# A change to a kernel

A Trainium2 kernel in raw Bass. Each change is traced through the code before it is run; then its result is given, and at the end why.

## The inputs

From the reference program:

~~~python
D_MODEL = 1024
BATCH = 1
SEQ = 512
DEPTH = 2
HEAD_DIM = 64
H_A = D_MODEL // HEAD_DIM
KV_A = 4
G_A = H_A // KV_A
WINDOW_A = 128
BLOCK_A = 128
H_B = D_MODEL // HEAD_DIM
DILATED_GROUPS = ((128, 1), (512, 4), (2048, 16))
N_GROUPS_B = len(DILATED_GROUPS)
BLOCK_B = 64
D_FF = -(-8 * D_MODEL // (3 * 256)) * 256
RMS_EPS = 1e-6
NEG = -1e30
DEPTH_2 = 1
CTX_LEN = 256
GRID_W = 64
H_M = 8
D_HM = 64
W_M = H_M * D_HM
H_R = 8
D_HR = 64
W_R = H_R * D_HR
MIX_W = W_M + W_R
W_LORA = 64
A_LORA = 64
G_LORA = 128
CONV_K = 3
CONV_CH = 2 * W_M + 3 * W_R
SECTION_WIDTHS = (W_M, W_M, W_R, W_R, W_R, W_M, W_M, 4 * H_M, W_LORA, W_LORA, A_LORA, G_LORA)
IN_COLS = sum(SECTION_WIDTHS)
SPLIT_POINTS = tuple(int(v) for v in np.cumsum(SECTION_WIDTHS)[:-1])
CHUNK = 64
N_GROUPS = 4
E_PER_GROUP = 8
N_EXPERTS = N_GROUPS * E_PER_GROUP
TOP_K_IN_GROUP = 2
D_EXPERT = 512
MOE_BLOCK = 256
ALPHA = (2.0 * DEPTH_2) ** 0.25
BETA = (8.0 * DEPTH_2) ** -0.25
DECAY_SCALE = math.exp(-0.5)
def setup_inputs(seed=0):
    out = dict(first_inputs(seed))
    for name, value in second_inputs(seed + 1).items():
        if name != "x":
            out[name + "_2"] = value
    return out
def setup_inputs(seed=0):
    import zlib
    import numpy as np
    out = dict(_drawn_inputs(seed))
    spreads = {}
    factors = {'norm_mix': 3.337,
     'sink_a': 21.344,
     'ctx_2': 3.955,
     'c_ctx_2': 3.542,
     'm_bias_i_2': 14.157,
     'm_bias_f_2': 2.698,
     'm_norm_w_2': 4.641,
     'r_kk_2': 138.409,
     'r_ka_2': 3.158,
     'r_norm_w_2': 4.119,
     'r_norm_b_2': 19.394,
     'ln2_b_2': 2.823,
     'rt_g_b_2': 19.681,
     'rt_e_b_2': 14.563}
    for name, (base, spread) in spreads.items():
        noise = np.random.default_rng([zlib.crc32(name.encode()), seed]).standard_normal(out[name].shape)
        drawn = base * np.exp(spread * noise) if base else spread * noise
        out[name] = jnp.asarray(drawn.astype(out[name].dtype))
    for name, factor in factors.items():
        out[name] = (out[name] * factor).astype(out[name].dtype)
    return out
~~~

## The kernel

This version passes the check below. Parts that the changes do not touch are left out, as marked.

~~~python
from contextlib import ExitStack
import numpy as np
import concourse.bass as bass
from concourse import mybir
F32 = mybir.dt.float32
F32R = mybir.dt.float32r
U32 = mybir.dt.uint32
ALU = mybir.AluOpType
ACT = mybir.ActivationFunctionType
AX = mybir.AxisListType
P = 128
D = 1024
DC = D // P
# ... lines 14 to 18 left out
FC = D_FF // P
BLOCKS = 16
UNIT = BLOCKS * P
RING = 4
EPS = 1e-6
FAR = 1e33
U_QKV_A = 12 * DC // BLOCKS
# ... lines 26 to 31 left out
class Weights:
    def __init__(self, ring, stream, loaded, used, hi_ready, lo_ready, units):
        self.ring, self.stream, self.loaded, self.used, self.units = ring, stream, loaded, used, units
        self.hi_ready, self.lo_ready = hi_ready, lo_ready
        self.at, self.split, self.whole_units = 0, 0, 0
# ... lines 37 to 40 left out
    def write_hi(self, act, j, i):
        n = self.at + i
        act.wait_ge(self.loaded[n % RING], 16 * (j + (n // RING + 1)))
        if n >= 2:
            act.wait_ge(self.used, j * RING + (n - 1))
        act.copy(self.hi[n % 2][:, :], self.ring[n % RING][:, :]).then_inc(self.hi_ready, 1)
    def write_lo(self, pool, j, i):
        n = self.at + i
        pool.wait_ge(self.hi_ready, j * RING + (self.split_at(n) + 1))
        pool.tensor_tensor(self.lo[n % RING][:, :], self.ring[n % RING][:, :],
                           self.hi[n % 2][:, :].bitcast(F32), ALU.subtract).then_inc(self.lo_ready, 1)
    def split_at(self, n):
        return n - self.whole_units
    def end(self, units, ahead=0):
        self.at += units
        self.split = ahead
# ... lines 57 to 62 stand in the diff
    def feed(self, sp, units, ahead=RING, first=0, rounds=0, between=None):
        def one(j, i):
            n = self.at + i
            sp.wait_ge(self.used, j * RING + (n + 1))
            sp.dma_start(self.ring[n % RING][:, :], self.stream[j * RING + (n + RING)]).then_inc(
                self.loaded[n % RING], 16)
        last = max(0, min(units - RING + ahead, self.units - RING - self.at))
        whole = last // RING
# ... lines 71 to 90 left out
def product(pe, dst, a, b, start, stop):
    pe.matmul(dst, a[0], b[0], start=start, stop=False)
    pe.matmul(dst, a[0], b[1], start=False, stop=False)
    return pe.matmul(dst, a[1], b[0], start=False, stop=stop)
class Core:
    def __init__(self, nc):
        self.nc, self.retired = nc, []
    def semaphores(self, name, names):
        fresh = [self.nc.alloc_semaphore(f"{name}_{n}") for n in names]
# ... lines 100 to 103 left out
class Normed:
    NAMES = ("h_hi_ready", "h_lo_ready", "summed", "mean_ready", "root_ready", "rstd_ready", "turned", "columns_ready")
    def __init__(self, ctx, nc, c, x, h, gain, name, columns=0, fresh=False):
        self.c, self.x, self.h, self.gain, self.columns, self.fresh = c, x, h, gain, columns, fresh
        self.squares = ctx.enter_context(nc.sbuf_tensor(f"{name}_squares", [P, 2, T], F32)) if fresh else None
# ... lines 109 to 123 left out
    def root(self, act):
        act.wait_ge(self.mean_ready, 1)
        act.activation(self.c.rstd[:, :], self.c.rstd[:, :], ACT.Sqrt).then_inc(self.root_ready, 1)
    def vector(self, dve, between=None):
# ... lines 128 to 140 left out
        dve.reciprocal(c.rstd[:, :], c.rstd[:, :]).then_inc(self.rstd_ready, 1)
# ... lines 142 to 150 left out
    def mean(self, dve):
        dve.wait_ge(self.summed, 1)
        dve.tensor_scalar(self.c.rstd[:, :], self.c.bank[5], 1.0 / D, EPS, ALU.mult, ALU.add).then_inc(self.mean_ready, 1)
# ... lines 154 to 157 left out
    def turn(self, pe):
        pe.wait_ge(self.rstd_ready, 1)
        for n in range(self.columns):
            for t in range(TT):
                tokens = self.c.rstd[:, t * P:(t + 1) * P] if n == 0 else self.c.rstd[:, :].rearrange("p (i r) -> p r i", r=4)[:, t, :]
                m = pe.transpose(self.c.bank[6 + n][:, t * P:(t + 1) * P], tokens, self.c.ident[:, :])
# ... lines 164 to 181 left out
def ffn_stage(nc, c, w, h, x, gain, name, next_gain=None, ahead=1, rows=()):
    with ExitStack() as ctx:
        def sb(n, shape, dt=F32):
            return ctx.enter_context(nc.sbuf_tensor(f"{name}_{n}", shape, dt))
# ... lines 186 to 194 left out
        bank = c.bank
        units = U_GATE_UP + U_DOWN
        with nc.Block() as block:
# ... lines 198 to 212 left out
            def _(pe):
                def gate_up(first, j, i):
                    unit = w.parts(pe, j, first + i)
                    if first + i >= 2:
                        pe.wait_ge(whole_ready, j * RING + (first + i - 1))
                    for half in range(2):
# ... lines 219 to 224 left out
                        m.then_inc((gate_done, w.used)[half], 1)
# ... lines 226 to 230 left out
                for m_ in range(DC):
                    if m_ >= 2:
                        pe.wait_ge(added, m_ - 1)
                    for k in range(FC):
                        b = m_ * FC + k
                        if b % BLOCKS == 0:
                            unit = w.parts(pe, 0, FC + b // BLOCKS)
# ... lines 238 to 242 left out
                        if b % BLOCKS == BLOCKS - 1:
                            m.then_inc(w.used, 1)
# ... lines 245 to 252 left out
            def _(act):
# ... lines 254 to 257 left out
                def one(j, i):
# ... lines 259 to 262 left out
                    act.copy(hidden[0][:, j * RING + i, :], whole[:, i % 2, :]).then_inc(hidden_hi_ready, 1)
# ... lines 264 to 273 left out
            def _(dve):
                normed.vector(dve)
                def one(j, i):
                    dve.wait_ge(gate_done, j * RING + (i + 1))
                    dve.tensor_tensor(silu[:, i % 2, :], bank[2 * (i % 2)][:, :], c.rstd[:, :], ALU.mult).then_inc(gated, 1)
                    dve.wait_ge(w.used, j * RING + (w.at + i + 1))
                    dve.tensor_tensor(whole[:, i % 2, :], bank[2 * (i % 2) + 1][:, :], c.rstd[:, :], ALU.mult).then_inc(up_ready, 1)
# ... lines 281 to 287 left out
                for m_ in range(DC):
                    if m_ < DC - 1:
                        dve.wait_ge(down_done, m_ + 1)
                    else:
                        dve.wait_ge(w.used, w.at + units)
# ... lines 293 to 306 left out
class ContextNorm:
# ... lines 308 to 310 left out
        self.c, self.src, self.parts, self.rows, self.scale, self.shift, self.kept = c, src, parts, rows, scale, shift, kept
# ... lines 312 to 315 left out
    def store(self, sp):
        sp.wait_ge(self.hi_ready, DC)
        sp.dma_start(self.kept[0], self.parts[0][:, :, :].bitcast(F32)).then_inc(self.stored, 16)
# ... lines 319 to 335 left out
    def scale_rows(self, dve):
# ... lines 337 to 342 left out
        for k in range(DC):
            dve.tensor_tensor(self.src[:, k, :], self.src[:, k, :], self.rows[:, 1, :], ALU.mult).then_inc(self.scaled, 1)
    def low(self, dve):
        for k in range(DC):
            dve.wait_ge(self.hi_ready, k + 1)
            dve.tensor_tensor(self.parts[1][:, k, :], self.src[:, k, :], self.parts[0][:, k, :].bitcast(F32), ALU.subtract).then_inc(self.lo_ready, 1)
    def square(self, act):
        for k in range(DC):
            act.wait_ge(self.centered, k + 1)
            act.activation(self.squares[:, k, :], self.src[:, k, :], ACT.Square).then_inc(self.squared, 1)
# ... lines 353 to 355 left out
    def place(self, act):
        for k in range(DC):
            act.wait_ge(self.scaled, k + 1)
            act.activation(self.src[:, k, :], self.src[:, k, :], ACT.Identity, bias=self.shift(k), scale=self.scale(k)).then_inc(self.placed, 1)
# ... lines 360 to 362 left out
    def high(self, act, k):
        act.wait_ge(self.placed, k + 1)
        act.copy(self.parts[0][:, k, :], self.src[:, k, :]).then_inc(self.hi_ready, 1)
def out_stage(nc, c, w, o, parts, x, name, kept=None, context=None):
    BANKS = 7 if context else 8
    with ExitStack() as ctx:
# ... lines 369 to 371 left out
        bank = c.bank
        if context:
            context.use(more)
        with nc.Block() as block:
# ... lines 376 to 392 left out
            def _(act):
                for k in range(DC):
                    act.copy(parts[0][:, k, :], o[:, k, :]).then_inc(o_hi_ready, 1)
# ... lines 396 to 410 left out
            def _(pe):
                for m_ in range(DC):
                    if m_ % 2 == 0:
                        unit = w.parts(pe, 0, m_ // 2)
# ... lines 415 to 422 left out
                    m.then_inc((chunk_done, w.used)[m_ % 2], 1)
# ... lines 424 to 428 left out
            def _(dve):
                for k in range(DC):
                    dve.wait_ge(o_hi_ready, k + 1)
                    dve.tensor_tensor(parts[1][:, k, :], o[:, k, :], parts[0][:, k, :].bitcast(F32), ALU.subtract).then_inc(o_ready, 1)
# ... lines 433 to 436 left out
                for m_ in range(DC):
                    if m_ % 2 == 0:
                        dve.wait_ge(chunk_done, m_ // 2 + 1)
                    else:
                        dve.wait_ge(w.used, w.at + m_ // 2 + 1)
# ... lines 442 to 450 left out
def project_a_stage(nc, c, w, h, x, x_of, ident, gain, q, k_, v, scale, constants):
    KVC = 2
    bank = c.bank
    with ExitStack() as ctx:
        normed = Normed(ctx, nc, c, x, h, gain, "proj_a", columns=1, fresh=True)
        fresh = c.semaphores("proj_a", normed.names() + ("chunk_done", "copied", "v_done", "v_copied", "scale_loaded",
                                                        "constants_loaded"))
        chunk_done, copied, v_done, v_copied, scale_loaded, constants_loaded = normed.use(fresh)
        with nc.Block() as block:
            @block.sync
            def _(sp):
# ... lines 462 to 464 left out
                sp.dma_start(c.ident[:, :], ident).then_inc(c.ident_loaded, 16)
# ... lines 466 to 477 left out
            def _(pe):
                for n in range(WARM_UP):
                    pe.matmul(bank[7][:, 0:P], c.ones[:, :], c.ones[:, :], start=True, stop=True)
                for m_ in range(DC + KVC):
                    if m_ % 2 == 0:
                        unit = w.parts(pe, 0, m_ // 2)
# ... lines 484 to 488 left out
                    if m_ >= 4:
                        pe.wait_ge(copied, m_ - 3)
# ... lines 491 to 496 left out
                    m.then_inc((chunk_done, w.used)[m_ % 2], 1)
                unit = w.parts(pe, 0, U_QKV_A - 1)
                pe.wait_ge(normed.columns_ready, 1)
                for t in range(TT):
                    for k in range(DC):
                        m = product(pe, bank[4 + t][:, 0:2 * P], [part[:, k, t * P:(t + 1) * P] for part in h],
                                    [part[:, 2 * k * P:2 * (k + 1) * P] for part in unit], k == 0, k == DC - 1)
                    m.then_inc(v_done if t < TT - 1 else w.used, 1)
            @block.scalar
            def _(act):
                w.write_hi(act, 0, 0)
# ... lines 508 to 510 left out
                w.write_hi(act, 0, 1)
# ... lines 512 to 514 left out
                for n in range(2, U_QKV_A):
                    w.write_hi(act, 0, n)
            @block.vector
            def _(dve):
# ... lines 519 to 521 left out
                for m_ in range(DC + KVC):
# ... lines 523 to 526 left out
                    else:
                        dve.wait_ge(w.used, w.at + m_ // 2 + 1)
                    if m_ < DC:
                        dve.scalar_tensor_tensor(out=q[:, m_, :], in0=bank[m_ % 4][:, :], scalar=scale[0][:, m_:m_ + 1], in1=c.rstd[:, :],
                                                 op0=ALU.mult, op1=ALU.mult).then_inc(copied, 1)
                    else:
                        dve.tensor_tensor(k_[:, m_ - DC, :], bank[m_ % 4][:, :], c.rstd[:, :], ALU.mult).then_inc(copied, 1)
                for t in range(TT):
                    if t < TT - 1:
                        dve.wait_ge(v_done, t + 1)
                    else:
                        dve.wait_ge(w.used, w.at + U_QKV_A)
# ... lines 539 to 542 left out
class Modulation:
    NAMES = ("cleared", "spread_ready", "pick_ready", "rows_turned", "strips_added", "mod_ready", "mod1_ready")
    def __init__(self, ctx, nc, c, w, cond, bias, mod, mod1):
        def sb(n, shape):
            return ctx.enter_context(nc.sbuf_tensor(f"ada_{n}", shape, F32))
# ... lines 548 to 558 left out
    def tensor(self, pe, n):
# ... lines 560 to 563 left out
        unit = self.w.arrived(pe, 0, n)
        for q in range(ADA_TILES):
            m = pe.matmul(self.c.bank[7][q * ADA_WIDE:(q + 1) * ADA_WIDE, :], self.spread[:, n % 2 * ADA_TILES + q, :], unit[:, q * T:(q + 1) * T],
                          start=(n % 2 == 0), stop=(n % 2 == 1))
        m.then_inc(self.w.used, 1)
# ... lines 569 to 575 left out
    def prepare(self, dve):
        dve.memset(self.spread[:, :, :], 0.0).then_inc(self.cleared, 1)
        dve.tensor_reduce(self.pick[:, :], self.c.ident[:, :].rearrange("p (n q) -> p q n", q=ADA_WIDE), AX.X, ALU.add).then_inc(self.pick_ready, 1)
    def turn(self, dve, g):
        dve.wait_ge(self.w.used, self.w.at + 2 * g + 2)
# ... lines 581 to 587 left out
class PairItem:
    def __init__(self, heads, slopes, dist, scores, values, out):
        self.heads, self.slopes, self.dist, self.scores, self.values, self.out = heads, slopes, dist, scores, values, out
        self.keys = dist.shape[-1]
def attention_stage(nc, c, w, items, name, sink, project=None, modulation=None):
    N = len(items)
    WIDE = max(i.keys for i in items)
    DEEP = 2 if WIDE <= T else 1
    LAG = 2
    SB = LAG + 1
    HALVES = range(2)
    with ExitStack() as ctx:
        def sb(n, shape):
            return ctx.enter_context(nc.sbuf_tensor(f"{name}_{n}", shape, F32))
        prob = sb("prob", [P, SB, 2, WIDE])
        probT = sb("probT", [P, 2, WIDE])
        top, negtop, den, sunk, total, rden = (sb(n, [P, N, 2]) for n in ("top", "negtop", "den", "sunk", "total", "rden"))
        (scores_done, biased, negtop_ready, sink_shifted, prob_ready, sunk_ready, total_ready, rden_ready, prob_scaled,
         turned, probT_ready, out_done, out_copied, pair_chunk_done, pair_chunk_copied, *more) = c.semaphores(name, (
             "scores_done", "biased", "negtop_ready", "sink_shifted", "prob_ready", "sunk_ready", "total_ready",
             "rden_ready", "prob_scaled", "turned", "probT_ready", "out_done", "out_copied", "pair_chunk_done",
             "pair_chunk_copied") + (Modulation.NAMES if modulation else ()))
        if modulation:
            modulation.use(more)
            w.whole_units += U_ADA
        O = c.bank[6]
        per = project.chunks if project else 0
        pairs = project.pairs if project else 0
# ... lines 616 to 623 stand in the diff
            pair, j = i // in_pair + 1, i % in_pair
            at = [n for n in range(per) if n * in_pair // per == j]
            return [(pair, n) for n in at] if pair < pairs else []
        def unit_of(pair, j):
            n = (pair * per + j) // 2 + 1
            return n if j % 2 == 0 and n < project.units else None
        with nc.Block() as block:
            if project:
                @block.sync
                def _(sp):
                    w.feed(sp, project.units)
# ... lines 635 to 638 left out
            if project:
                @block.gpsimd
                def _(pool):
                    for n in range(w.split, project.units + 1):
                        w.write_lo(pool, 0, n)
            if modulation:
                @block.gpsimd
                def _(pool):
# ... lines 647 to 670 stand in the diff
                    pe.wait_ge(probT_ready, 2 * i + 2)
                    if i >= 1:
                        pe.wait_ge(out_copied, i)
                    n = it.keys // P
                    for t in range(n):
                        for half in HALVES:
                            m = pe.matmul(O[half * DH:(half + 1) * DH, 0:P], it.values[half][t], probT[:, half, t * P:(t + 1) * P],
                                          start=(t == 0), stop=(t == n - 1))
                    m.then_inc(out_done, 1)
                for j in range(per):
                    pair_chunk(0, j)
                for i in range(N + LAG + 1):
# ... lines 683 to 707 stand in the diff
                    modulation.add_strips(pe)
            @block.vector
            def _(dve):
                def scale_of(i):
                    dve.wait_ge(prob_ready, 2 * i + 2)
                    if sink is not None:
                        dve.wait_ge(sunk_ready, i + 1)
                        dve.tensor_tensor(total[:, i, :], den[:, i, :], sunk[:, i, :], ALU.add).then_inc(total_ready, 1)
                        dve.wait_ge(total_ready, i + 1)
                    src = den if sink is None else total
                    dve.reciprocal(rden[:, i, :], src[:, i, :]).then_inc(rden_ready, 1)
                    dve.wait_ge(rden_ready, i + 1)
                    keys = items[i].keys
                    for half in HALVES:
                        dve.tensor_scalar(prob[:, i % SB, half, 0:keys], prob[:, i % SB, half, 0:keys], rden[:, i, half:half + 1], None,
                                          ALU.mult).then_inc(prob_scaled, 1)
                def copy_out(i):
                    dve.wait_ge(out_done, i + 1)
                    dve.tensor_copy(items[i].out, O[:, 0:P]).then_inc(out_copied, 1)
                if modulation:
                    modulation.prepare(dve)
                for j in range(per):
                    project.copy(dve, w, 0, j, pair_chunk_done, pair_chunk_copied)
                for i in range(N + LAG + 1):
                    if i < N:
                        it = items[i]
                        dve.wait_ge(scores_done, i + 1)
                        if i >= SB:
                            dve.wait_ge(turned, 2 * (i - SB) + 2)
                        for half in HALVES:
                            dve.tensor_tensor_reduce(prob[:, i % SB, half, 0:it.keys], S(i, half)[:, 0:it.keys], it.dist, -it.slopes[half],
                                                     -3e38, ALU.add, ALU.max, top[:, i, half:half + 1]).then_inc(biased, 1)
                        dve.wait_ge(biased, 2 * i + 2)
                        dve.tensor_scalar(negtop[:, i, :], top[:, i, :], -1.0, None, ALU.mult).then_inc(negtop_ready, 1)
                        if sink is not None:
# ... lines 743 to 753 stand in the diff
                            if n % 2 == 1:
                                modulation.turn(dve, n // 2)
                if modulation:
# ... lines 757 to 762 stand in the diff
                    w.write_hi(act, 0, j // 2 + 1)
                for i in range(N + LAG):
                    if i < N:
                        it = items[i]
                        act.wait_ge(negtop_ready, i + 1)
                        for half in HALVES:
                            act.activation(prob[:, i % SB, half, 0:it.keys], prob[:, i % SB, half, 0:it.keys], ACT.Exp,
                                           bias=negtop[:, i, half:half + 1], accum_out=den[:, i, half:half + 1]).then_inc(prob_ready, 1)
# ... lines 771 to 788 stand in the diff
def attention_a_items(q, k_, v, dist, o):
    items = []
    for m in range(DC):
        heads = [m // 4 * 8 + m % 4 + 4 * half for half in range(2)]
        kvs = [m // 4 * 2 + half for half in range(2)]
        rows = [slice(half * DH, (half + 1) * DH) for half in range(2)]
        for b in range(TT):
            first, last = max(0, b - 1), min(TT, b + 2)
            off = (first - b + 1) * P
            keys = (last - first) * P
            items.append(PairItem(heads, [slopes()[h] for h in heads], dist[:, off:off + keys],
# ... lines 800 to 802 left out
    return items
def attention_b_items(qk, v, dist, o):
    items = []
    for m in range(DC):
# ... lines 807 to 809 left out
        buf = qk[m % 2]
        for r in range(TT):
            tile = slice(r * P, (r + 1) * P)
            items.append(PairItem(heads, [slopes()[h] for h in heads],
                                  dist[:, r, :],
                                  [[(buf[s, 0, tile], buf[s, 1, :], 0) for s in rows],
                                   [(buf[s, 2, tile], buf[s, 3, tile], T) for s in rows],
                                   [(buf[s, 4, tile], buf[s, 5, tile], T + P) for s in rows]],
                                  [[v[:, 0, t, at] for t in range(TT)] + [v[:, 1, r, at], v[:, 2, r, at]] for at in cols],
                                  o[:, m, :].rearrange("p (i r) -> p r i", r=4)[:, r, :]))
    return items
class ProjectB:
# ... lines 822 to 834 stand in the diff
        if j % 2 == 0:
            eng.scalar_tensor_tensor(out=dst, in0=src, scalar=self.scale[:, pair:pair + 1], in1=rstd, op0=ALU.mult, op1=ALU.mult).then_inc(copied, 1)
        else:
            eng.tensor_tensor(dst, src, rstd, ALU.mult).then_inc(copied, 1)
def values_b_stage(nc, c, w, h, x, gain, v, dist, constants):
    with ExitStack() as ctx:
        normed = Normed(ctx, nc, c, x, h, gain, "v_b", columns=2)
        whole_dist = ctx.enter_context(nc.sbuf_tensor("whole_dist", [P, TT, T + 2 * P], F32))
# ... lines 843 to 846 left out
        with nc.Block() as block:
# ... lines 848 to 859 left out
            def _(pe):
                normed.tensor(pe)
                for n in range(6):
# ... lines 863 to 869 left out
                    for k in range(DC):
                        if k % 4 == 0:
                            unit = w.parts(pe, 0, 2 * n + k // 4)
                        if n == 0:
                            pe.wait_ge(normed.h_lo_ready, k + 1)
                        for t in range(TT):
                            rows = [part[:, k, t * P:(t + 1) * P] if g == 0 else part[:, k, :].rearrange("p (i r) -> p r i", r=4)[:, t, :]
                                    for part in h]
                            m = product(pe, c.bank[n % 2 * 4 + t][:, :], rows, [part[:, k % 4 * T:(k % 4 + 1) * T] for part in unit],
                                        k == 0, k == DC - 1)
                        if k % 4 == 3:
                            m.then_inc(w.used, 1)
            @block.scalar
            def _(act):
                for k in range(DC):
                    normed.scalar(act, k)
                w.write_hi(act, 0, 1)
                normed.root(act)
                for n in range(6):
                    w.write_hi(act, 0, 2 * n + 2)
                    if n < 5:
                        w.write_hi(act, 0, 2 * n + 3)
                    if n == 0:
                        act.wait_ge(normed.columns_ready, 2)
                    act.wait_ge(w.used, w.at + 2 * n + 2)
# ... lines 895 to 897 left out
                    if n == 2:
                        act.wait_ge(dist_loaded, 16)
                        act.copy(dist[0], whole_dist[:, :, :]).then_inc(dist_ready, 1)
            @block.vector
            def _(dve):
                normed.vector(dve)
                for n in range(6):
                    dve.wait_ge(w.used, w.at + 2 * n + 2)
# ... lines 906 to 912 left out
CTX = 256
TA = CTX + T
# ... lines 915 to 917 left out
CONV_CHUNKS = 5 * MC
# ... lines 919 to 924 left out
U_IN_COLUMNS = 14
U_OUT2 = DC * DC // BLOCKS
E_GROUPS, E_EACH = 4, 8
EXPERTS = E_GROUPS * E_EACH
# ... lines 929 to 932 left out
class Entry:
# ... lines 934 to 957 left out
    def scalar(self, act):
# ... lines 959 to 967 left out
        for k in range(DC):
# ... lines 969 to 971 left out
            act.copy(self.h[0][k][:, CTX:TA], self.z[:, k, :]).then_inc(self.h_hi_ready, 1)
# ... lines 973 to 1011 left out
    def step(ins, wait=True):
# ... lines 1013 to 1019 left out
class Gates:
# ... lines 1021 to 1079 left out
    def tensor(self, pe, c):
        pe.wait_ge(self.post_ready, 3)
        pe.wait_ge(self.pre_ready, 1)
        for n in range(3 * TAT):
            a, t = n // TAT, n % TAT
            pe.matmul(c.bank[6 + n // 9][:, n % 9 * GR:(n % 9 + 1) * GR], self.g.rows[a][0:GR, t * P:(t + 1) * P],
                      c.ident[0:GR, 0:GR], start=True, stop=True).then_inc(self.turned, 1)
def project_in_stage(nc, c, w, h, u, pads, entry, gates, constants):
    items = [("conv", m) for m in range(CONV_CHUNKS)] + [("lw", 0), ("la", 0), ("lg", 0), ("li", 0), ("lf", 0)]
# ... lines 1089 to 1092 left out
    chunk_done, copied, convolved, v_copied_act, v_copied_dve, silu_done, ones_written, constants_loaded, *rest = c.semaphores(
# ... lines 1094 to 1100 left out
    def complete(eng, n):
        if ends[n]:
            eng.wait_ge(w.used, w.at + chunk_of[n] // 2 + 1)
# ... lines 1104 to 1109 left out
    with nc.Block() as block:
# ... lines 1111 to 1126 left out
        def _(pe):
            entry.tensor(pe)
            for n, (kind, m) in enumerate(items):
                q = chunk_of[n]
                if kind != "lf" and q % 2 == 0:
                    unit = w.parts(pe, 0, q // 2)
# ... lines 1133 to 1135 left out
                wide = P // 2 if kind in ("la", "li", "lf") else P
                parts = [(lat(n), slice(CTX, TA))] + ([(con(n), slice(0, CTX))] if kind not in ("mo", "lg") else [])
# ... lines 1138 to 1148 left out
            for k in range(DC):
                if k % 4 == 0:
                    unit = w.parts(pe, 0, U_IN_COLUMNS + k // 4)
# ... lines 1152 to 1158 left out
        def _(act):
# ... lines 1160 to 1167 left out
            for n, (kind, m) in enumerate(items):
# ... lines 1169 to 1187 left out
                elif kind in ("li", "lf"):
                    dst, b = (u.li, u.bias[0:64, 0:1]) if kind == "li" else (u.lf, u.bias[0:64, 1:2])
# ... lines 1190 to 1266 left out
def mlstm_stage(nc, c, u, g, hsum):
    with ExitStack() as ctx:
        def sb(n, shape):
            return ctx.enter_context(nc.sbuf_tensor(f"ml_{n}", shape, F32))
# ... lines 1271 to 1285 left out
        with nc.Block() as block:
            @block.tensor
            def _(pe):
# ... lines 1289 to 1295 left out
                def scores(n):
# ... lines 1297 to 1428 left out
LEVELS = 7
def rwkv_prepare_stage(nc, c, u, r, f, rates_of, mask_loads):
    N = 2 * MC
    RB = 2
    with ExitStack() as ctx:
        def sb(n, shape):
            return ctx.enter_context(nc.sbuf_tensor(f"rp_{n}", shape, F32))
# ... lines 1436 to 1464 left out
        def halves(x):
            return x.rearrange("p (h j) t -> p h j t", h=2)
        def sums(i):
            return c.wide[i % 2][:, :].rearrange("p (h x) -> p h x", h=2)[:, :, 0:3 * (P + 2)].rearrange("p h (j t) -> p h j t", t=P + 2)
        with nc.Block() as block:
# ... lines 1470 to 1645 left out
            def _(dve):
# ... lines 1647 to 1651 left out
                def keys(m):
# ... lines 1653 to 1714 left out
def rwkv_stage(nc, c, r, f, masks, hsum, mixed, mo, room):
    with ExitStack() as ctx:
        def sb(n, shape, dt=F32):
            return ctx.enter_context(nc.sbuf_tensor(f"rw_{n}", shape, dt))
        both = range(2)
# ... lines 1720 to 1727 left out
        S, S2 = [sb(f"S{d}", [P, MC, DH]) for d in both], [sb(f"S2{d}", [P, MC, DH]) for d in both]
# ... lines 1729 to 1739 left out
        QB, XB, XTB = c.bank[0], c.bank[1], c.bank[2:4]
        side = [c.bank[4:6], c.bank[6:8]]
        half = [slice(0, DH), slice(DH, P)]
# ... lines 1743 to 1745 left out
        def place(h):
# ... lines 1747 to 1757 left out
        with nc.Block() as block:
# ... lines 1759 to 1800 left out
            def _(pe):
# ... lines 1802 to 1829 left out
                def q_step(p, k, d, g):
# ... lines 1831 to 1838 left out
                    for e in range(4):
                        h = 4 * g + e
                        dst = QB[:, e * DH:(e + 1) * DH]
# ... lines 1842 to 1994 left out
            def _(dve):
# ... lines 1996 to 2027 left out
                def finish(p, d):
# ... lines 2029 to 2031 left out
                    if t >= 2:
                        dve.wait_ge(y_done[d], sum(q >= 2 for q in ORDER[d][:p + 1]))
                        y, part = mixed[:, MC:, (t - 2) * P:(t - 1) * P], side[d][0].rearrange("p (m t) -> p m t", t=P)
# ... lines 2035 to 2143 left out
class HeadNorm:
    NAMES = ("hn_heads_ready", "hn_summed", "hn_centered", "hn_squared", "hn_square_summed", "hn_var_ready", "hn_root_ready", "hn_rstd_ready",
             "hn_gain_ready", "hn_spread", "hn_shift_ready", "hn_scaled", "hn_gained", "hn_mixed_ready", "x_back")
    def __init__(self, ctx, nc, c, mixed, g, bonus):
# ... lines 2148 to 2150 left out
        self.rstd = ctx.enter_context(nc.sbuf_tensor("hn_rstd", [P, T], F32))
# ... lines 2152 to 2213 left out
        self.parts, self.stats, self.rstd, self.eps = sb("norm_parts", [P, 2, 6]), sb("norm_stats", [P, steps, 2]), sb("norm_rstd", [P, steps]), sb("norm_eps", [P, 1])
# ... lines 2215 to 2233 left out
def route_stage(nc, c, w, o, x, kept, g, bonus, rows, hT, consts, loads, route, tokens):
    NR = E_GROUPS + EXPERTS
    rt, rt_bias, iota, earlier, pairs = consts
    with ExitStack() as ctx:
        def sb(n, shape, dt=F32):
            return ctx.enter_context(nc.sbuf_tensor(f"rt_{n}", shape, dt))
# ... lines 2240 to 2259 left out
        before, total = counts[:, 0:TT * EXPERTS], counts[:, TT * EXPERTS:]
        logits, SLOTS_AT = c.bank[2][:, 0:TT * NR], c.bank[1][:, 0:2 * P]
        TURN = c.wide[0], c.wide[2]
        with nc.Block() as block:
# ... lines 2264 to 2278 left out
            def _(pe):
                def tile(t, halves, first_k, last_k):
                    for k in range(first_k, last_k):
                        if k >= MC:
                            pe.wait_ge(head.mixed_ready, k - MC + 1)
                        unit = w.arrived(pe, 0, k // 2)
# ... lines 2285 to 2483 left out
def experts_stage(nc, c, w, route, tokens, pair_rows, rows_of, rows_loaded):
    ALL = U_EXPERT * EXPERTS
    base = w.at
    with ExitStack() as ctx:
        def sb(n, shape, dt=F32):
            return ctx.enter_context(nc.sbuf_tensor(f"ex_{n}", shape, dt))
# ... lines 2490 to 2511 left out
        with nc.Block() as block:
# ... lines 2513 to 2607 left out
            def _(act):
                act.wait_ge(blank_ready, 1)
                act.activation(begun[:, 0:1], blank[:, :], ACT.Silu).then_inc(low_read, 1)
                def hi(e, at):
# ... lines 2612 to 2652 left out
            def _(dve):
                dve.memset(begun[:, 1:2], 0.0).then_inc(high_read, 1)
                def lo(e, at):
# ... lines 2656 to 2696 left out
def tail_stage(nc, c, route, pair_rows, rows, rows_loaded, out):
    with ExitStack() as ctx:
        def sb(n, shape):
            return ctx.enter_context(nc.sbuf_tensor(f"tail_{n}", shape, F32))
        both, x = sb("both", [P, TT, 2, D]), route.normed
# ... lines 2702 to 2748 left out
def second_block(nc, c, w, a, x, mod, mod1, mod_rows, ctx_parts, out, upto, dump):
    with ExitStack() as block_ctx:
        def sb(n, shape, dt=F32):
            return block_ctx.enter_context(nc.sbuf_tensor(n, shape, dt))
# ... lines 2753 to 2760 left out
        def at(part, which=0, plus=False):
            return lambda k: (mod1 if plus else mod)[:, part * DC + k, which:which + 1]
        with ExitStack() as mixer_ctx:
            def sm(n, shape, dt=F32):
                return mixer_ctx.enter_context(nc.sbuf_tensor(n, shape, dt))
# ... lines 2766 to 2779 left out
            with ExitStack() as in_ctx:
                def si(n, shape, dt=F32):
                    return in_ctx.enter_context(nc.sbuf_tensor(n, shape, dt))
# ... lines 2783 to 2785 left out
                with ExitStack() as m_ctx:
                    def smm(n, shape, dt=F32):
                        return m_ctx.enter_context(nc.sbuf_tensor(n, shape, dt))
# ... lines 2789 to 2793 left out
                    with ExitStack() as p_ctx:
                        def sp_(n, shape, dt=F32):
                            return p_ctx.enter_context(nc.sbuf_tensor(n, shape, dt))
# ... lines 2797 to 2826 left out
                masks, wide = Bag(), 2 * 4 * P + 2 * (LEVELS - 1) * DH + DH
# ... lines 2828 to 2857 left out
    at = 0
    for n, wide in names:
# ... lines 2860 to 2866 left out
def first_block(nc, c, w, a, x, mod, mod1, mod_rows, ctx_parts, upto, dump):
    with ExitStack() as first:
        h = tuple(first.enter_context(nc.sbuf_tensor(n, [P, DC, T], F32R)) for n in ("h_hi", "h_lo"))
        w.hi = [first.enter_context(nc.sbuf_tensor(f"unit_hi{i}", [P, UNIT], F32R)) for i in range(2)]
        c.rstd, c.squares = (first.enter_context(nc.sbuf_tensor(n, [P, T], F32)) for n in ("rstd", "squares"))
        c.rstd_columns = first.enter_context(nc.sbuf_tensor("rstd_columns", [P, 2, TT], F32))
        with ExitStack() as layer:
            def sl(n, shape):
                return layer.enter_context(nc.sbuf_tensor(n, shape, F32))
# ... lines 2876 to 2884 left out
            parts = [layer.enter_context(nc.sbuf_tensor(f"ctx_{n}", [P, DC, CTX], F32R)) for n in ("hi", "lo")]
# ... lines 2886 to 2895 left out
        with ExitStack() as layer:
            def sl(n, shape, dt=F32):
                return layer.enter_context(nc.sbuf_tensor(n, shape, dt))
            v = sl("v_b", [P, 3, TT, D])
            kept, o = nc.dram_tensor("x_kept", [P, DC, T], F32, kind="Internal").ap(), x
            qk = [sl(f"qk{i}", [P, 6, T]) for i in range(2)]
# ... lines 2902 to 2912 left out
def program(nc, a, out, upto=99, dump=None):
    with ExitStack() as ctx:
        def sb(n, shape, dt=F32):
            return ctx.enter_context(nc.sbuf_tensor(n, shape, dt))
        c = Core(nc)
        ring, lo = [], []
# ... lines 2919 to 2923 left out
        c.wide = [ctx.enter_context(nc.psum_tensor(f"wide{i}", [P, 1024], F32)) for i in range(4)]
        c.bank = [c.wide[i // 2][:, i % 2 * 512:(i % 2 + 1) * 512] for i in range(8)]
        c.ident = sb("ident", [P, P])
# ... lines 2927 to 2932 left out
                    nc.alloc_semaphore("used"), nc.alloc_semaphore("unit_hi_ready"), nc.alloc_semaphore("unit_lo_ready"), units)
        w.lo = lo
# ... lines 2935 to 2976 left out
        for half in range(2):
# ... lines 2978 to 2986 left out
    at = np.cumsum([0, DM, DM, DM, DM, DM, DM, DM, 4 * NH, 64, 64, 64, P])
# ... lines 2988 to 3016 left out
def mixer_constants():
    pair = np.zeros((P, 8, P), np.float32)
# ... lines 3019 to 3023 left out
    before = [i[:, None] < i[None, :], i[:, None] > i[None, :]]
# ... lines 3025 to 3092 left out
~~~

## The check

Each version is built for the chip and then run in the instruction-level simulator with its race detector on. The run must end, and the outputs must be finite and agree with the reference within bounds. A version can fail by a data race, a semaphore race, a deadlock, NaN or inf, wrong values, a read of memory that it has not written, or a refusal by the build. The simulator fills memory that was never written with NaN and refuses most reads of bytes that still belong to an earlier tile. The race detector takes semaphore waits and drains, with what follows from them, as order. Queue order serves between TensorE's matmuls and transposes, except in the row-tile case below; on another engine it does not order a compute instruction's write after an earlier compute instruction's read, whatever the distance. It also counts as data races, when nothing orders them, two engines on one PSUM bank and 32-partition quadrant, reads included; two matmuls from different row tiles of one tiling mode into one bank and quadrant; and two Pool instructions in which different Q7 cores both read or both write the same 16 partitions, the cores being counted from each operand's start partition. A wait on an engine's compute instruction covers its earlier compute instructions. Most reads of SBUF or PSUM bytes last written under another tensor's name are refused, padding included.

## Change 1, to the kernel above

~~~diff
--- before.py
+++ after.py
@@ -57,6 +57,9 @@
     def parts(self, pe, j, i):
         n = self.at + i
         pe.wait_ge(self.lo_ready, j * RING + (self.split_at(n) + 1))
+        return self.hi[n % 2], self.lo[n % RING]
+    def halves(self, i):
+        n = self.at + i
         return self.hi[n % 2], self.lo[n % RING]
     def load(self, sp, n):
         sp.dma_start(self.ring[n % RING][:, :], self.stream[n]).then_inc(self.loaded[n % RING], 16)
@@ -616,8 +619,19 @@
         in_pair = N // pairs if pairs else N + 1
         def S(i, half):
             return c.bank[2 * half + i % 2] if DEEP == 2 else c.wide[half]
-        def PT(half):
-            return c.bank[4 + half] if DEEP == 2 else c.wide[2]
+        def PT(i, half):
+            if DEEP == 2:
+                return [c.bank[4 + half]]
+            if half == 1 and i >= N - in_pair:
+                return [c.bank[7], O[:, P:3 * P]]
+            return [c.wide[2]]
+        def PT_parts(i, half):
+            at, parts = 0, []
+            for place in PT(i, half):
+                wide = min(place.shape[-1], items[i].keys - at)
+                parts.append((place, at, wide))
+                at += wide
+            return parts
         def chunks_after(i):
             if not project or i >= N:
                 return []
@@ -647,24 +661,31 @@
                     w.write_lo(pool, 0, U_ADA)
             @block.tensor
             def _(pe):
-                def pair_chunk(pair, j):
+                def pair_chunk(pair, j, ks=range(DC)):
                     n = pair * per + j
-                    if n >= 1:
-                        pe.wait_ge(pair_chunk_copied, n)
-                    unit = w.parts(pe, 0, n // 2)
-                    for k in range(DC):
+                    if ks[0] == 0:
+                        before = n - 1 if n < per else n
+                        if before >= 1:
+                            pe.wait_ge(pair_chunk_copied, before)
+                        w.parts(pe, 0, n // 2)
+                    unit = w.halves(n // 2)
+                    for k in ks:
                         b = (n % 2 * DC + k) * P
-                        m = product(pe, c.bank[7][:, :], [part[:, b:b + P] for part in unit],
+                        m = product(pe, project.bank_of(pair, j), [part[:, b:b + P] for part in unit],
                                     [part[:, k, :] for part in project.h], k == 0, k == DC - 1)
-                    m.then_inc((pair_chunk_done, w.used)[n % 2], 1)
+                    if ks[-1] == DC - 1:
+                        m.then_inc((pair_chunk_done, w.used)[n % 2], 1)
                 def transposes(i, half):
                     n = 2 * i + half
                     pe.wait_ge(prob_scaled, n + 1)
-                    before = n - 1 if DEEP == 1 else n - 2
+                    before = n - 2 if DEEP == 2 or i >= N - in_pair + 1 or len(PT(i, half)) == 2 else n - 1
                     if before >= 0:
                         pe.wait_ge(probT_ready, before + 1)
-                    for t in range(items[i].keys // P):
-                        m = pe.transpose(PT(half)[:, t * P:(t + 1) * P], prob[:, i % SB, half, t * P:(t + 1) * P], c.ident[:, :])
+                    for place, at, wide in PT_parts(i, half):
+                        if at and i >= 1:
+                            pe.wait_ge(out_copied, i)
+                        for t in range(wide // P):
+                            m = pe.transpose(place[:, t * P:(t + 1) * P], prob[:, i % SB, half, at + t * P:at + (t + 1) * P], c.ident[:, :])
                     m.then_inc(turned, 1)
                 def values(i):
                     it = items[i]
@@ -683,25 +704,27 @@
                     chunks = chunks_after(i)
                     if i < N:
                         it = items[i]
-                        if project and i % in_pair == 0:
-                            pe.wait_ge(pair_chunk_copied, (i // in_pair + 1) * per)
                         if i >= DEEP:
                             pe.wait_ge(biased, 2 * (i - DEEP) + 2)
-                        for parts in it.scores:
+                        for n, parts in enumerate(it.scores):
+                            if project and i % in_pair == 0:
+                                pe.wait_ge(pair_chunk_copied, i // in_pair * per + 2 * n + 2)
                             for half, (lhs, rhs, at) in enumerate(parts):
                                 m = pe.matmul(S(i, half)[:, at:at + rhs.shape[-1]], lhs, rhs, start=True, stop=True)
                         m.then_inc(scores_done, 1)
+                    for chunk in chunks[:-1]:
+                        pair_chunk(*chunk)
                     if LAG + 1 <= i:
                         values(i - LAG - 1)
                     if modulation:
                         for n in modulation.units_at(i, N):
                             modulation.tensor(pe, n)
-                    for chunk in chunks[:1]:
-                        pair_chunk(*chunk)
+                    for chunk in chunks[-1:]:
+                        pair_chunk(*chunk, range(DC // 2))
                     if LAG <= i < N + LAG:
                         transposes(i - LAG, 0)
-                    for chunk in chunks[1:]:
-                        pair_chunk(*chunk)
+                    for chunk in chunks[-1:]:
+                        pair_chunk(*chunk, range(DC // 2, DC))
                     if LAG <= i < N + LAG:
                         transposes(i - LAG, 1)
                 if modulation:
@@ -743,11 +766,16 @@
                             at = it.heads[0]
                             dve.tensor_tensor(sunk[:, i, :], sink[:, at:it.heads[1] + 1:it.heads[1] - at], top[:, i, :],
                                               ALU.subtract).then_inc(sink_shifted, 1)
+                    out_first = len(PT(i, 1)) == 2
+                    if i >= LAG + 1 and out_first:
+                        copy_out(i - LAG - 1)
                     if 0 <= i - LAG + 1 < N:
                         scale_of(i - LAG + 1)
-                    if i >= LAG + 1:
+                    for chunk in chunks_after(i)[:-1]:
+                        project.copy(dve, w, *chunk, pair_chunk_done, pair_chunk_copied)
+                    if i >= LAG + 1 and not out_first:
                         copy_out(i - LAG - 1)
-                    for chunk in chunks_after(i):
+                    for chunk in chunks_after(i)[-1:]:
                         project.copy(dve, w, *chunk, pair_chunk_done, pair_chunk_copied)
                     if modulation:
                         for n in modulation.units_at(i, N):
@@ -757,6 +785,10 @@
                     modulation.finish(dve)
             @block.scalar
             def _(act):
+                def write_due(due):
+                    for n in due:
+                        if n:
+                            w.write_hi(act, 0, n)
                 if modulation:
                     modulation.scalar(act)
                 for j in range(0, per, 2):
@@ -771,18 +803,21 @@
                         if sink is not None:
                             act.wait_ge(sink_shifted, i + 1)
                             act.activation(sunk[:, i, :], sunk[:, i, :], ACT.Exp).then_inc(sunk_ready, 1)
-                    for chunk in chunks_after(i):
-                        if unit_of(*chunk):
-                            w.write_hi(act, 0, unit_of(*chunk))
+                    due = [unit_of(*chunk) for chunk in chunks_after(i)]
+                    if len(due) == 2 or i < LAG:
+                        write_due(due)
                     if i == N - 2:
                         w.write_hi(act, 0, project.units if project else U_ADA)
                     if i >= LAG:
-                        keys = items[i - LAG].keys
                         if i - LAG >= 1:
                             act.wait_ge(out_done, i - LAG)
                         for half in HALVES:
                             act.wait_ge(turned, 2 * (i - LAG) + half + 1)
-                            act.copy(probT[:, half, 0:keys], PT(half)[:, 0:keys]).then_inc(probT_ready, 1)
+                            for place, at, wide in PT_parts(i - LAG, half):
+                                copied = act.copy(probT[:, half, at:at + wide], place[:, 0:wide])
+                            copied.then_inc(probT_ready, 1)
+                            if half == 0 and len(due) == 1:
+                                write_due(due)
     w.end(project.units if project else U_ADA, 1)
 def slopes():
     return [2.0 ** (-8.0 * (h + 1) / HEADS) for h in range(HEADS)]
@@ -822,13 +857,15 @@
     chunks, pairs, units = 6, DC, U_QK_B * DC
     def __init__(self, c, h, qk, scale):
         self.c, self.h, self.qk, self.scale = c, h, qk, scale
+    def bank_of(self, pair, j):
+        return self.c.bank[7 if pair or j % 2 else 4][:, :]
     def copy(self, eng, w, pair, j, done, copied):
         n = pair * self.chunks + j
         if n % 2 == 0:
             eng.wait_ge(done, n // 2 + 1)
         else:
             eng.wait_ge(w.used, w.at + n // 2 + 1)
-        src, dst, rstd = self.c.bank[7][:, :], self.qk[pair % 2][:, j, :], self.c.rstd[:, :]
+        src, dst, rstd = self.bank_of(pair, j), self.qk[pair % 2][:, j, :], self.c.rstd[:, :]
         if j != 1:
             src, rstd = (v.rearrange("p (i r) -> p r i", r=4) for v in (src, rstd))
             dst = dst.rearrange("p (r i) -> p r i", r=4)
~~~

### Trace

1. The diff, hunk by hunk.
- `halves(i)` returns `hi[n % 2], lo[n % RING]` without the `lo_ready` wait.
- `PT(i, half)` is a list. With DEEP 1, half 1, i >= N - in_pair, it is bank 7 plus `O[:, P:3 * P]` (bank 6). `PT_parts` cuts the keys over it.
- `pair_chunk` takes `ks`, its `before` is one less in pair 0, and its bank comes from `bank_of`.
- `transposes` has a new `before`, and an `out_copied` wait ahead of the O part.
- Scores wait per part on `pair_chunk_copied`. Chunks are reordered, and the last one is split around `transposes(.., 0)`.
- DVE moves `copy_out` and the chunk copies.
- ACT moves `write_hi` and copies `PT_parts`.
- `bank_of`: bank 4 for even j of pair 0, otherwise bank 7.

2. Sizes. Stage A has keys up to 384, so DEEP is 2, and `project` is None. `PT` gives `[bank[4 + half]]`, one part of up to 384 columns; `before` is n-2 as it was; `out_first` is false; the chunk lists are empty. Order and banks stay as they were. Stage B has 768 keys, so DEEP is 1: N=32, pairs=8, in_pair=4, per=6. `n * 4 // 6 == j` gives chunks [0,1], [2], [3,4], [5] for j = 0..3.

3. Pair 0 chunks. Do two chunks collide in one bank? Chunk 0 goes to bank 4 and chunk 1 to bank 7, without waits. Chunk 2 (bank 4) waits copied>=1, so chunk 0 has been read; chunk 3 waits 2, chunk 4 waits 3, chunk 5 waits 4. Chunk 6 (pair 1, bank 7) has `before` 6, and chunk 7 waits 7. DVE therefore reads one bank while PE fills the other. `copy` takes `bank_of(pair, j)` with the same arguments, and its completion waits still match `(pair_chunk_done, w.used)[n % 2]`.

4. Bank 4 then belongs to `wide[2]`. `transposes(0, 0)` is issued at trip 2, after scores(0) waited for copied 2, 4 and 6. Chunk 4's read of bank 4 has finished by then.

5. Staged score waits. Part n of a pair reads `buf[s, 2n]` and `buf[s, 2n+1]`. At i=4p the wait is 6p+2n+2, which counts chunks 0..2n+1 of pair p. For i=28 the values are 44, 46, 48, and 48 is the total of all chunks. Later items of a pair follow on the same queue. Every value needed is reached by DVE no later than trip i-1.

6. Split chunk. Does an interleaved transpose disturb the open sum in bank 7? Chunks exist only for i < 28, where the transposes are of item i-2 <= 25 and go to `wide[2]`, banks 4 and 5. The Trainium skill's PSUM page says a starting matmul clears bits only in its own bank and written quadrants. Bank 7 keeps its bits, k=4 has start False, and k=7 carries the increment.

7. Weights in the second half, without a wait. The first half has waited on `lo_ready` for the unit on the same queue. `write_hi` of unit u+2 waits for used>=u+1, given only by the odd chunk's last matmul of unit u. The ring reload and `lo` reuse rest on the same count. Nothing is overwritten between the halves.

8. `before` around the switch. Item 27 uses `wide[2]` for both halves.
- (28,0): n=56, before 55, wait 56: (27,1) has been copied out of `wide[2]`.
- (28,1): bank 7 and O, before 55. The DVE chunk reads of bank 7 ended with the wait for 48 at trip 28, and this is trip 30.
- (29,0): n=58, before 56, wait 57: (28,0) has left `wide[2]`.
- (29,1): before 57, wait 58: (28,1) has left banks 7 and 6.
- (31,1): n=63, wait 62, the same pattern.

9. Bank 6 has three engines. Can two meet? PE writes `O[:, P:3P]` for item i after `out_copied` >= i, so DVE has read item i-1. ACT reads it after `turned` 2i+2. `values(i)` waits `probT_ready` 2i+2, whose increment sits on the last of ACT's two copies, so both reads are over. DVE then reads O[:, 0:P] after `out_done` i+1, and the next transposes into O wait for that copy. The phases are strictly ordered. The values start with start=True on each half's partitions, so the transposed bits do not add.

10. Is there a cycle through that new `out_copied` wait? At trip 30 PE issues scores(30), values(27), transposes(28,0), then waits out_copied 28. DVE at trip 30 does the bias of item 30 (scores done; turned 56 came at trip 29), then `copy_out(27)` because `out_first` holds, then `scale_of(29)`. `copy_out(27)` needs values(27), which PE has issued. At trip 28 `copy_out(25)` needs values(25), whose probT ACT wrote at trip 27. At trip 33 PE needs prob data of item 31, scaled by DVE at trip 32. No wait points forward.

11. Middle trip with two chunks, i=6: chunks (2,3) and (2,4). PE runs scores(6), chunk 15, values(3), half of chunk 16, transposes(4,0), the rest, transposes(4,1). Chunk 16 waits copied 16. DVE copies chunk 15 after `scale_of(5)` and before `copy_out(3)`; it needs only chunk 15 done. Chunk 16 uses unit 8, written at i=5. ACT at i=6 writes unit 9, which needs used>=8: chunk 15, issued before anything that needs this trip's ACT copies. Closed.

12. One-chunk trip, i=5: chunk 14, `due` [8]. ACT copies half 0 of item 3 after turned 7, then writes unit 8, needing used>=7 (chunk 13, trip 4). PE's rest of chunk 14 uses unit 7, written at i=4. For i=1, `i < LAG` writes it early and the half-0 branch is not entered, so nothing is written twice. At i=7 `due` is [None]. For pair 7, j=4 gives n=24; with 48 chunks at two a unit `units` is 24, so None, and trip 30 writes unit 24 as before.

13. Operands. ACT copies PSUM F32 of 512 and 256 columns into `probT[.., 0:512]` and `[512:768]`, inside 768. Each transpose is 128 columns, within one bank. The index `at + t * P` reaches 640..767. No SBUF was added.

14. DVE writing `qk[(p+1) % 2]` at trip 4p follows scores_done 4p+1, so pair p-1's reads are over.

15. Weighing. The riskiest access is the use of bank 6 for transposed columns beside the output. It is closed by `pe.wait_ge(out_copied, i)` and by `copied.then_inc(probT_ready, 1)` on the last copy, while DVE's early `copy_out` avoids the cycle. No fault was found, so the forecast is a pass.

Verdict before the run: it passes the check (chance of passing: 90 in 100).

### Result

The version passed the check. It also gave the right result on a Trainium2 chip.

## Why change 1 passed

A near version failed with a data race:

~~~text
PsumBankConflict: PSUM bank conflict (core 0): Activation READ(wide2) and the earlier PE WRITE(wide2) both use PSUM bank 5, partitions 0-31, and nothing orders them: the earlier instruction is PE instruction #5249 and engine Activation is only synchronized with PE instructions through #5243.
Prior Instruction I-7670 :  PE Matmult out=[dt.float32@wide2_set+896:[[1024, 128], [1, 128]]] in=[dt.float32@ident_set:[[128, 128], [1, 128]], dt.float32@att_b_prob_set+2944:[[4608, 128], [1, 128]]] start_tensor_calc=True stop_tensor_calc=True is_transpose=True tile_size=(128, 128) tile_position=(0, 0)  update:S[att_b_turned]++1
[cut]
~~~

From that version to this one:

~~~diff
--- before.py
+++ after.py
@@ -624,5 +624,5 @@
                 return [c.bank[4 + half]]
             if half == 1 and i >= N - in_pair:
-                return [c.bank[7], c.bank[5][:, 2 * P:]]
+                return [c.bank[7], O[:, P:3 * P]]
             return [c.wide[2]]
         def PT_parts(i, half):
@@ -683,4 +683,6 @@
                         pe.wait_ge(probT_ready, before + 1)
                     for place, at, wide in PT_parts(i, half):
+                        if at and i >= 1:
+                            pe.wait_ge(out_copied, i)
                         for t in range(wide // P):
                             m = pe.transpose(place[:, t * P:(t + 1) * P], prob[:, i % SB, half, at + t * P:at + (t + 1) * P], c.ident[:, :])
@@ -765,9 +767,12 @@
                             dve.tensor_tensor(sunk[:, i, :], sink[:, at:it.heads[1] + 1:it.heads[1] - at], top[:, i, :],
                                               ALU.subtract).then_inc(sink_shifted, 1)
+                    out_first = len(PT(i, 1)) == 2
+                    if i >= LAG + 1 and out_first:
+                        copy_out(i - LAG - 1)
                     if 0 <= i - LAG + 1 < N:
                         scale_of(i - LAG + 1)
                     for chunk in chunks_after(i)[:-1]:
                         project.copy(dve, w, *chunk, pair_chunk_done, pair_chunk_copied)
-                    if i >= LAG + 1:
+                    if i >= LAG + 1 and not out_first:
                         copy_out(i - LAG - 1)
                     for chunk in chunks_after(i)[-1:]:
~~~

From item 28 on, half 1 of stage B's 768 transposed columns goes to bank 7 and `O[:, P:3 * P]` in bank 6, which also holds the value products. The Trainium skill's PSUM page makes any two engines on one bank and quadrant at once a collision, even at disjoint columns.

In bank 6, `pe.wait_ge(out_copied, i)` puts the transposes of item i after DVE's read of item i-1. ACT reads after `turned` 2i+2. `values(i)` waits `probT_ready` 2i+2, whose increment sits on the last ACT copy. DVE reads after `out_done`.

The near version used `c.bank[5][:, 2 * P:]`, inside `wide[2]`. Half 0's 768 columns also fill bank 5's first 256, which ACT copies after `turned` 2i+1. Half 1's transposes waited only for `probT_ready` 2i, so nothing held them behind that copy. The message shows it: a PE transpose to `wide2` at +896, the last 128 columns, against an ACT read of `wide2` in bank 5. That the ACT read is half 0's copy of the same item is likely; its instruction is not printed. The new place keeps half 1 out of `wide[2]`. The conflict rule comes from the check, the skill page and the message alike.

The trace in hindsight. The forecast was right. Steps 8 and 9 decided it: the `before` values and the order in bank 6 recount correctly. Step 15 is false where it says "DVE's early `copy_out` avoids the cycle". At trip 30 `scale_of(29)` waits `prob_ready` 60, which ACT gives at its trip 29 ahead of that trip's probT copies, and which does not need `out_copied` 28. With `copy_out(27)` after it, PE would wait longer, but the printed waits form no cycle (not run). Step 12 took `units` as 24 from 48 chunks at two a unit; the value of `U_QK_B` is left out. The result settles the doubts over the unwaited `halves`, the split sum in bank 7 and the staged score waits, for the simulator run and the chip run made.

To carry over. When a change places part of a PSUM tile in spare columns of another bank, list every engine that touches that whole bank in each quadrant and find the wait between each pair, since disjoint columns do not separate them.
